# A change to a kernel

A Trainium2 kernel in raw Bass. Each change is traced through the code before it is run; then its result is given, and at the end why.

## The inputs

From the reference program:

~~~python
D_MODEL = 1024
BATCH = 1
SEQ = 1024
DEPTH = 1
RWKV_HEAD = 64
D_RWKV = D_MODEL // 2
N_RWKV_HEADS = D_RWKV // RWKV_HEAD
DECAY_LORA = 64
AAA_LORA = 64
GATE_LORA = 160
LN_X_EPS = 64e-5
D_CONV = D_MODEL // 2
CONV_WIDTH = 3
N_MEM = 256
N_XHEADS = 4
XHEAD_DIM = D_MODEL // N_XHEADS
D_FF = 4 * D_MODEL
RMS_EPS = 1e-6
SPLITS = (D_RWKV, D_RWKV, D_RWKV, DECAY_LORA, AAA_LORA, GATE_LORA,
          D_CONV, D_CONV, D_CONV,
          D_MODEL, D_MODEL)
D_IN = sum(SPLITS)
RWKV_COLS = 3 * D_RWKV + DECAY_LORA + AAA_LORA + GATE_LORA
CHUNK = 64
SB_BLOCK = 128
EPS = 1e-6
DN_HEADS = 4
DN_DK = 128
DN_DV = 128
DN_CONV = 4
SB_HEADS = 8
SB_DH = 64
DN_WIDTH = DN_HEADS * DN_DV
SB_WIDTH = SB_HEADS * SB_DH
N_BRANCH = 2
A_QKV1 = 2 * DN_HEADS * DN_DK + DN_WIDTH
A_Z1 = A_QKV1 + DN_WIDTH
A_B1 = A_Z1 + DN_HEADS
A_A1 = A_B1 + DN_HEADS
B_QKV1 = A_A1 + 3 * SB_WIDTH
B_Z1 = B_QKV1 + SB_WIDTH
G1 = B_Z1 + N_BRANCH * D_MODEL
PROJ_WIDTH = G1
_drawn_inputs = setup_inputs
def setup_inputs(seed=0):
    out = dict(first_inputs(seed))
    for name, value in second_inputs(seed + 1).items():
        if name != "x":
            out[name + "_2"] = value
    return out
def setup_inputs(seed=0):
    import zlib
    import numpy as np
    out = dict(_drawn_inputs(seed))
    spreads = {}
    factors = {'b_gate': 8.0,
     'w_lora_w': 8.0,
     'a0': 5.452,
     'k_k': 3.851,
     'k_a': 3.616,
     'ln_x_w': 3.795,
     'ln_x_b': 8.0,
     'norm_xattn': 8.0,
     'norm_mem': 6.83,
     'norm_gain_2': 4.627,
     'b_gate_2': 8.0,
     'dn_out_gain_2': 8.0,
     'sb_q_gain_2': 8.0,
     'sb_k_gain_2': 8.0}
    for name, (base, spread) in spreads.items():
        noise = np.random.default_rng([zlib.crc32(name.encode()), seed]).standard_normal(out[name].shape)
        drawn = base * np.exp(spread * noise) if base else spread * noise
        out[name] = __import__('jax').numpy.asarray(drawn.astype(out[name].dtype))
    for name, factor in factors.items():
        out[name] = (out[name] * factor).astype(out[name].dtype)
    return out
~~~

## The kernel

This version passes the check below. Parts that the changes do not touch are left out, as marked.

~~~python
from contextlib import ExitStack
import concourse.bass as bass
from concourse import mybir
F32 = mybir.dt.float32
F32R = mybir.dt.float32r
ALU = mybir.AluOpType
ACT = mybir.ActivationFunctionType
AX_X = mybir.AxisListType.X
P = 128
SEQ = 1024
HALF = 512
D = 1024
KT = D // P
# ... lines 14 to 30 left out
def wait(eng, sem, value):
    if not (isinstance(value, int) and value <= 0):
        eng.wait_ge(sem, value)
def apart(c, eng):
    eng.sem_inc(c.passed, 1)
class Steps:
    def __init__(self, sem):
        self.sem, self.total, self.shift = sem, 0, 0
    def mark(self, ins):
        ins.then_inc(self.sem, 1)
        self.total += 1
        return self.total + self.shift
    def wait(self, eng, value=None):
        wait(eng, self.sem, self.total + self.shift if value is None else value)
# ... lines 45 to 56 left out
def first(i):
# ... lines 58 to 135 left out
    def multiply_early(self, pe, parts, hi, lo, before, banks=None):
# ... lines 137 to 174 left out
    def subtract(self, eng, beside=None):
# ... lines 176 to 201 left out
class LateNorm:
    def __init__(self, c, name, weights, dst, gain=None):
        self.c, self.name, self.weights, self.dst = c, name, weights, dst
        self.gain = (lambda k: vec(c, gain, k)) if gain else (lambda k: c.both_gains[:, k:k + 1])
# ... lines 206 to 208 left out
    def begin(self):
        self.rounded, self.split, self.squared, self.added = (self.c.sem(f"{self.name}_{n}")
                                                              for n in ("rounded", "split", "squared", "added"))
        self.totalled, self.summed, self.made = (self.c.sem(f"{self.name}_{n}") for n in ("totalled", "summed", "made"))
    def round(self, act, k):
        c = self.c
        act.activation(self.dst[0][:, k], c.x[:, k], ACT.Copy, scale=self.gain(k)).then_inc(self.rounded, 1)
    def square(self, act, k, n=0, scale=1.0):
        if k > 1:
            act.wait_ge(self.added, len(self.sq) * (k - 2) + n + 1)
        act.activation(self.sq[n] if k else self.acc[n], self.c.x[:, k], ACT.Square, scale=scale).then_inc(self.squared, 1)
# ... lines 220 to 228 left out
    def dve_add(self, dve, k):
        each = len(self.sq)
        for n in range(each):
            dve.wait_ge(self.squared, each * k + n + 1)
            if k > 1:
                dve.wait_ge(self.added, each * (k - 2) + n + 1)
            dve.tensor_tensor(self.acc[n], self.acc[n], self.sq[n], ALU.add).then_inc(self.added, 1)
# ... lines 236 to 240 left out
    def act_root(self, act):
        act.wait_ge(self.summed, 1)
        act.activation(self.factor[:], self.c.ps[:, 4:6].rearrange("p b n -> p (b n)"), ACT.Sqrt, bias=self.c.eps[:, 0:1],
                       scale=1.0 / D).then_inc(self.made, 1)
    def dve_total(self, dve):
        dve.wait_ge(self.squared, KT)
        dve.wait_ge(self.added, KT - 2)
        dve.tensor_tensor(self.acc[0], self.acc[0], self.sq[0], ALU.add).then_inc(self.totalled, 1)
# ... lines 249 to 251 left out
class LateNorms(LateNorm):
# ... lines 253 to 264 left out
    def square(self, act, k, n=0, scale=1.0):
        if k > 1:
            act.wait_ge(self.added, 2 * (k - 2) + n + 1)
        act.activation(self.squares(n, k) if k else self.acc[n], self.c.x[:, k], ACT.Square, scale=scale).then_inc(self.squared, 1)
    def dve_add(self, dve, k):
        for n in range(2):
            dve.wait_ge(self.squared, 2 * k + n + 1)
            if k > 1:
                dve.wait_ge(self.added, 2 * (k - 2) + n + 1)
            dve.tensor_tensor(self.acc[n], self.acc[n], self.squares(n, k), ALU.add).then_inc(self.added, 1)
    def banks_free(self, pe):
        pe.wait_ge(self.added, 2 * (self.IN_BANKS - 1))
# ... lines 277 to 279 left out
    def dve_total(self, dve):
        for n in range(2):
            dve.wait_ge(self.squared, 2 * (KT - 1) + n + 1)
            dve.wait_ge(self.added, 2 * (KT - 3) + n + 1)
            dve.tensor_tensor(self.acc[n], self.acc[n], self.squares(n, KT - 1), ALU.add).then_inc(self.added, 1)
        dve.wait_ge(self.added, 2 * (KT - 1))
        dve.scalar_tensor_tensor(out=self.acc[1], in0=self.acc[0], scalar=EPS, in1=self.acc[1], op0=ALU.mult,
                                 op1=ALU.add).then_inc(self.totalled, 1)
    def act(self, act, k):
# ... lines 289 to 291 left out
        self.square(act, k)
        self.square(act, k, 1, vec(self.c, "norm_final", k))
class Core:
    pass
def open_core(nc, ctx, dram):
# ... lines 297 to 302 left out
    def sem(name):
        c.stage_sems.append(ctx.enter_context(nc.semaphore(name)))
        return c.stage_sems[-1]
    c.sem = sem
    c.x = sb("x_t", [P, KT, SEQ])
    c.h_base = (nc.sbuf_base + 31) // 32 * 32
    c.h_hi = sb("h_hi", [P, KT, SEQ], F32R)
    c.h_lo = sb("h_lo", [P, KT, SEQ], F32R)
    c.w_raw = sb("w_raw", [P, 3, KT, P])
    c.w_base = (nc.sbuf_base + 31) // 32 * 32
# ... lines 313 to 320 left out
    c.lower = sb("lower", [P, P])
    c.level_t = sb("level_t", [P, P])
    c.eps = sb("eps", [P, 6])
    c.both_gains = sb("both_gains", [P, KT])
    c.lmid = sb("lmid", [P, CT, CHUNKS + 1])
# ... lines 326 to 332 stand in the diff
    c.tiles, c.loads = 0, [0, 0, 0]
    c.a_steps, c.v_steps = Steps(c.sem("act_steps")), Steps(c.sem("dve_steps"))
    c.g_steps, c.t_steps = Steps(c.sem("pool_steps")), Steps(c.sem("pe_steps"))
    c.begun, c.passed = c.sem("ident_ready"), c.sem("waits_passed")
    c.scratch = {}
# ... lines 338 to 344 left out
def at(c, off, name, shape, dt=F32):
    return c.nc.alloc_sbuf_tensor_at(name, shape, dt, offset=(c.aux_base + 31) // 32 * 32 + off)
# ... lines 347 to 410 left out
def tile_of(src, first=0):
# ... lines 412 to 510 left out
HK = KT // 2
GROUPS = 8
class MlpStream:
# ... lines 514 to 517 left out
    def __init__(self, c):
# ... lines 519 to 526 left out
        self.rounded, self.pooled, self.used = (c.sem(f"op_{n}") for n in ("rounded", "pooled", "used"))
        self.units, self.total = KT + 8 * GROUPS, 2 * KT + self.GROUP_OPS * GROUPS
    def pair_op(self, g, q):
        return 2 * KT + self.GROUP_OPS * g + self.PAIR_OPS * q
# ... lines 531 to 570 left out
        into, sem = c.w_raw[:, unit % RAW], self.loaded[unit % RAW]
# ... lines 572 to 594 left out
    def round(self, act, o):
        if o >= self.total:
            return
        kind, unit, m, count = self.place(o)
        wait(act, self.used, o - RING + 1)
        at_unit, src = self.source(o)
        if at_unit is None:
            act.wait_ge(self.pooled, count + self.SUMS[m])
        else:
            self.wait_loaded(act, at_unit)
        act.copy(self.hi(o)[:], src).then_inc(self.rounded, 1)
# ... lines 606 to 613 left out
    def sum_into(self, pool, o, a, b, op, after):
        wait(pool, self.used, o - RING + 1)
# ... lines 616 to 635 left out
    def product(self, pe, o, out, hi, lo, start=True, stop=True, before=None):
        pe.wait_ge(self.pooled, self.ready(o))
        w_hi, w_lo = self.hi(o), self.lo(o)
        for k in range(HK):
            if before:
                before(k)
            for w, a in ((w_hi, hi), (w_hi, lo), (w_lo, hi)):
                last = pe.matmul(out, w[:, k], a(k), start=start and k == 0 and w is w_hi and a is hi,
                                 stop=stop and k == HK - 1 and w is w_lo, skip_group_check=True)
        return last
    def plain_tile(self, pe, k, banks, hi, lo, before=None):
        ps = self.c.ps
        for half in range(2):
# ... lines 649 to 651 left out
            for j in range(HK):
# ... lines 653 to 655 left out
                for w, a in ((w_hi, hi), (w_hi, lo), (w_lo, hi)):
                    for h, bank in enumerate(banks):
                        last = pe.matmul(ps[:, bank], w[:, j], a[:, at_k, h * HALF:(h + 1) * HALF],
                                         start=at_k == 0 and w is w_hi and a is hi, stop=at_k == KT - 1 and w is w_lo)
            last.then_inc(self.used, 1)
    def multiply_early(self, pe, parts, hi, lo, before, banks=None):
        self.plain_tile(pe, 0, range(2), hi, lo, before)
class MlpNorm(LateNorm):
    def __init__(self, c, aux):
        self.c, self.name = c, "norm_mlp"
        self.gain = lambda k: vec(c, "norm_mlp", k)
        self.factor = c.nc.alloc_sbuf_tensor_at("norm_mlp_factor", [P, SEQ], F32, offset=c.w_base + 4096 * RING)
        self.sq = [self.factor[:]]
        self.acc = [at(c, aux, "norm_mlp_acc", [P, SEQ])[:]]
        self.columns = at(c, aux + 4096, "norm_mlp_columns", [P, 2 * TILES])
# ... lines 671 to 677 stand in the diff
        for t in range(TILES):
            last = pe.matmul(c.ps[:, self.bank, 2 * t:2 * t + 2], self.acc[0][:, t * P:(t + 1) * P], c.ones[:, 0:2], start=True,
                             stop=True, skip_group_check=True)
        last.then_inc(self.columned, 1)
    def dve_invert(self, dve):
        dve.wait_ge(self.columned, 1)
        dve.tensor_scalar(self.columns[:], self.c.ps[:, self.bank, 0:2 * TILES], 1.0 / D, EPS, ALU.mult, ALU.add).then_inc(self.inverted, 1)
        dve.wait_ge(self.inverted, 1)
        dve.reciprocal(self.columns[:], self.columns[:]).then_inc(self.inverted, 1)
    def pe_spread(self, pe, h):
        c = self.c
        pe.wait_ge(self.inverted, 2)
        wait(pe, self.kept, h)
        for t in range(4):
            one = self.columns[:, 2 * (4 * h + t):2 * (4 * h + t) + 1].broadcast_to([P, P])
            last = pe.matmul(c.ps[:, self.bank, t * P:(t + 1) * P], one, c.ident[:], start=True, stop=True, skip_group_check=True)
        last.then_inc(self.spread, 1)
    def act_keep(self, act, h):
        act.wait_ge(self.spread, h + 1)
        act.copy(self.factor[:, h * HALF:(h + 1) * HALF], self.c.ps[:, self.bank]).then_inc(self.kept, 1)
def xo_mlp(c, s, src, late):
    nc, ps = c.nc, c.ps
    br_hi, br_lo = src
    half = [slice(0, HALF), slice(HALF, SEQ)]
    hid_hi, hid_lo = (at(c, BRANCH + 16384 * n, f"hid_{name}", [P, HK, SEQ], F32R) for n, name in enumerate(("hi", "lo")))
    rectified = at(c, BRANCH + 16384, "hid_rectified", [P, HK, SEQ])
    t3, t4 = ([at(c, 16384 * n + 8192 * m, f"mlp_t{n + 3}{'hl'[m]}", [P, HK, HALF], F32R) for m in range(2)] for n in range(2))
    t2 = [at(c, 2 * BRANCH + 8192 * m, f"mlp_t2{'hl'[m]}", [P, HK, HALF], F32R) for m in range(2)]
    norm = MlpNorm(c, 2 * BRANCH + 16384)
# ... lines 707 to 718 stand in the diff
    t1 = [lambda k, buf=buf: buf[:, k, half[1]] for buf in (c.h_hi, c.h_lo)]
    b21 = [lambda k, buf=buf: buf[:, HK + k, half[0]] for buf in (c.h_hi, c.h_lo)]
    b22 = [lambda k, buf=buf: buf[:, HK + k, half[1]] for buf in (c.h_hi, c.h_lo)]
    t2_at, t3_at, t4_at = ([lambda k, buf=buf: buf[:, k] for buf in t] for t in (t2, t3, t4))
    def down_halves(n):
# ... lines 724 to 728 left out
    with nc.Block() as block:
# ... lines 730 to 737 left out
        def _(pool):
# ... lines 739 to 745 left out
            for u in range(2):
                pool.wait_ge(s.used, s.total - 2 + u)
                late.weights.split_tile(pool, 0, u)
            late.weights.ahead = 2
        @block.tensor
        def _(pe):
            for k in range(1, KT):
                wait(pe, added, k - 1)
# ... lines 754 to 789 stand in the diff
                    for place, h in enumerate(down_halves(0)):
                        pe.wait_ge(hid_ready, done + (4, 4, 7 - h, 6 + 2 * (1 - h))[k] if k != 2 else done + (5, 7)[h])
                        for w, a in ((w_hi, hid_hi), (w_hi, hid_lo), (w_lo, hid_hi)):
                            last = pe.matmul(ps[:, bank_of(g, 0, place)], w[:, k], a[:, k, half[h]],
                                             start=k == 0 and w is w_hi and a is hid_hi, stop=k == HK - 1 and w is w_lo)
                        if k == HK - 1:
                            last.then_inc(s.used if place else half_done, 1)
            def down(g, n):
                o = s.down_op(g, n)
                for place, h in enumerate(down_halves(n)):
                    wait(pe, down_free, 16 * g + 2 * n + place - 2)
                    last = s.product(pe, o, ps[:, bank_of(g, n, place)], lambda k: hid_hi[:, k, half[h]], lambda k: hid_lo[:, k, half[h]])
                    last.then_inc(s.used if place else half_done, 1)
# ... lines 803 to 805 left out
                down_first(g)
                for n in range(1, KT):
                    down(g, n)
            late.banks_free(pe)
# ... lines 810 to 908 stand in the diff
                    s.round(act, o + 8)
                    round_hidden(p, 1, 1, 1, E)
                    s.round(act, o + 9)
                    round_hidden(p, 2, 0, 1, C)
                    s.round(act, o + 10)
                    round_hidden(p, 3, 1, 0, DD)
                for n in range(KT):
                    s.round(act, s.down_op(g, n) + 4)
# ... lines 917 to 920 left out
        def _(dve):
            v = c.v_steps
            def split_b(k):
                dve.wait_ge(h_rounded, k + 1)
                cut = half[0] if k < HK else slice(0, SEQ)
# ... lines 926 to 956 stand in the diff
                                  ALU.add).then_inc(added, 1)
# ... lines 958 to 986 stand in the diff
            def evict(p, product, k, h, bank):
                dve.wait_ge(s.used, s.pair_op(p // 2, p % 2) + product + 1)
                r = rectified[:, 2 * (p % 2) + k, half[h]]
                v.mark(dve.scalar_tensor_tensor(out=r, in0=ps[:, bank], scalar=0.0, in1=norm.factor[:, half[h]], op0=ALU.max,
                                                op1=ALU.mult))
                v.wait(dve)
                dve.scalar_tensor_tensor(out=ps[:, bank], in0=ps[:, bank], scalar=0.0, in1=r, op0=ALU.max,
                                         op1=ALU.mult).then_inc(evicted, 1)
            def split_hidden(p, n, k, h, bank):
                at_k = 2 * (p % 2) + k
# ... lines 997 to 1028 stand in the diff
                    end_fifth(p)
                    dve.wait_ge(xadded, 2 * p + 2)
                    evict(p, 4, 1, 1, E)
                    evict(p, 5, 0, 1, C)
                    split_hidden(p, 1, 1, 1, E)
                    evict(p, 6, 1, 0, DD)
                    split_hidden(p, 2, 0, 1, C)
                    split_hidden(p, 3, 1, 0, DD)
                for n in range(KT):
                    for place, h in enumerate(down_halves(n)):
                        if place:
                            dve.wait_ge(s.used, s.down_op(g, n) + 1)
# ... lines 1041 to 1043 left out
                    if g == GROUPS - 1:
                        if n:
                            late.dve_rest(dve, n - 1)
                        if n > 1:
                            late.dve_add(dve, n - 1)
            late.dve_rest(dve, KT - 1)
            late.dve_total(dve)
# ... lines 1051 to 1055 left out
DECAY = -0.6065306597126334
STORED = ["a_t", "r_t", "k_t", "b_t", "v_t", "bonus_t", "gate_t"]
class LoraTail:
    def __init__(self, c, weights):
        self.c, self.weights = c, weights
    def act_copy(self, act, plain, mu):
# ... lines 1062 to 1064 left out
        act.activation(plain[:, 1:SEQ + 1], c.ps[:, 4:6].rearrange("p b n -> p (b n)"), ACT.Copy, scale=mu).then_inc(self.copied, 1)
# ... lines 1066 to 1073 left out
def rwkv_features(c):
# ... lines 1075 to 1112 left out
    def build(scan_in, tail):
        weights.begin()
        with nc.Block() as block:
# ... lines 1116 to 1205 left out
            def _(act):
# ... lines 1207 to 1220 left out
                def copy(i, n):
                    weights.done(act, i, n)
                    if n:
                        wait(act, stored[("r_t", "v_t")[n - 1]], 16 * i)
                    act.copy(plain[n][:, 0:1], c.eps[:, 3:4]).then_inc(copied, 1)
                    act.activation(plain[n][:, 1:SEQ + 1], both(2 * n), ACT.Copy,
                                   scale=vec(c, "mu_shift", i + order[n])).then_inc(copied, 1)
                stage(0)
                tail.act_copy(act, plain[2], vec(c, "mu_shift", 14))
                for i in range(CT):
# ... lines 1231 to 1246 left out
                    act.activation(l_prev[:], l_prev[:], ACT.Exp, scale=DECAY).then_inc(exps, 1)
                    act.activation(e_neg[:], l_b[:], ACT.Exp, scale=-DECAY).then_inc(negated, 1)
                    act.wait_ge(negated, i + 1)
                    act.activation(l_b[:], l_b[:], ACT.Exp, scale=DECAY).then_inc(exps, 1)
# ... lines 1251 to 1253 left out
            def _(dve):
# ... lines 1255 to 1267 left out
                def decay(i):
# ... lines 1269 to 1282 left out
                    dve.sem_inc(decayed, 1)
                for i in range(CT):
# ... lines 1285 to 1305 left out
                    dve.sem_inc(weighed, 1)
# ... lines 1307 to 1368 left out
def inverse_pe(pe, n, products, masks, i, dve_events, banks, n_t, t, start="tt0"):
# ... lines 1370 to 1388 left out
def inverse_add_dve(dve, n, products, masks, i, pe_events, banks, t, t_t):
    dve.wait_ge(products, nth(pe_events, f"t{n}", i))
    for bank, buf, which in ((banks[1], t, 0), (banks[2], t_t, 1)):
        if which or n < LEVELS - 1:
            dst = side_of(buf[:].rearrange("p h n -> p (h n)"), n, which)
            dve.tensor_tensor(dst, dst, side_of(bank, n, which), ALU.add).then_inc(masks, 1)
# ... lines 1395 to 1433 left out
    def wait(self, eng, i):
        eng.wait_ge(self.loaded[i % 2], 64 * (i // 2 + (1 if i % 2 else 2)))
def rwkv_scan(c, following, first_in):
    nc = c.nc
    ps = c.ps
# ... lines 1439 to 1456 left out
    u, sa, state, kept = (buf(n, [P, CT, BLOCK]) for n in ("u", "sa", "state", "kept"))
# ... lines 1458 to 1480 left out
    def product(eng, name, i):
        if i >= 0:
            eng.wait_ge(products, pe_count[name, i])
# ... lines 1484 to 1486 left out
    def copy(eng, name, i):
        if i >= 0:
            eng.wait_ge(copied, act_count[name, i])
# ... lines 1490 to 1500 left out
    with nc.Block() as block:
# ... lines 1502 to 1546 left out
        def _(pool):
            pool.wait_ge(masks_in, 16)
            def keep(i, b):
                f = factor[:, b, :, i:i + 1].broadcast_to([P, CT, BLOCK])
                pool.tensor_tensor(kept[:], state[:], f, ALU.mult).then_inc(filled, 1)
            def scale(i, n):
# ... lines 1553 to 1755 left out
        def _(act):
            act.activation(factor[:], c.lend[:].rearrange("p c (n two) -> p two c n", two=2), ACT.Exp,
                           scale=DECAY).then_inc(factored, 1)
            def part(bank, cut):
                return ps[:, bank, cut].rearrange("p (c n) -> p c n", n=BLOCK)
            def whole(dst, bank):
                act.copy(dst[:], ps[:, bank].rearrange("p (c b n) -> p b c n", b=2, n=BLOCK)).then_inc(copied, 1)
# ... lines 1763 to 1882 left out
BRANCH = KT * SEQ * 4
def place(buf, i, h):
    return buf[:, bass.ds(i, 1), h * HALF:(h + 1) * HALF].rearrange("p a n -> p (a n)")
class RwkvOutput:
# ... lines 1887 to 1918 left out
    def act_after(self, act, i, h):
        act.wait_ge(self.summed, i * 4 + (2 * h + 2))
        wait(act, self.made, i * 2 + h)
        act.activation(self.root[:], self.c.ps[:, 5], ACT.Sqrt, bias=self.c.eps[:, 1:2], scale=1.0 / HEAD).then_inc(self.rooted, 1)
# ... lines 1923 to 1984 left out
        v.mark(dve.scalar_tensor_tensor(out=o, in0=o, scalar=vec(c, "dn_out_gain_2"), in1=self.root[:],
                                        op0=ALU.mult, op1=ALU.mult))
# ... lines 1987 to 1998 left out
        self.copied, self.product, self.ended, self.made, self.rounded, self.split = (
            c.sem(f"conv_{n}") for n in ("copied", "product", "ended", "made", "rounded", "split"))
# ... lines 2001 to 2065 left out
def gates(c, name, w_in, first_column, bias):
# ... lines 2067 to 2071 left out
    def build(side, sig, after=None, late=None, following=lambda sp, weights: None):
# ... lines 2073 to 2082 left out
        with nc.Block() as block:
# ... lines 2084 to 2180 left out
            def _(dve):
                def evict(i, u):
                    weights.done(dve, i, u)
                    wait(dve, gated, i * per + u)
                    apart(c, dve)
                    dve.tensor_tensor(fresh[:], c.ps[:, 2 * (u % 2):2 * (u % 2) + 2].rearrange("p b n -> p (b n)"), factor[:],
                                      ALU.mult).then_inc(freed, 1)
# ... lines 2188 to 2200 left out
def merge(c, name, w_a, w_b):
# ... lines 2202 to 2209 left out
    def build(following):
# ... lines 2211 to 2215 left out
        scaled, made = ([c.sem(f"{name}_{n}{h}") for h in range(2)] for n in ("scaled", "made"))
        rounded, split = ([c.sem(f"{name}_{n}{h}") for h in range(2)] for n in ("rounded", "split"))
        with nc.Block() as block:
# ... lines 2219 to 2246 left out
            def _(pe):
# ... lines 2248 to 2262 left out
                def banks(last):
                    for h in range(2):
                        pe.wait_ge(scaled[h], 2 * KT if last else 2 * KT - 2)
# ... lines 2266 to 2304 left out
class Vectors:
# ... lines 2306 to 2310 left out
    def pieces(self, group):
        d = self.c.dram
        for name, n in VECTORS:
# ... lines 2314 to 2331 left out
            for k, (at_row, src) in enumerate(parts):
                done = 0
                while done < src.shape[0]:
# ... lines 2335 to 2337 left out
                    first = k * 64 if name.startswith("sb_") else 0
# ... lines 2339 to 2345 left out
class Start:
# ... lines 2347 to 2375 left out
        def keep(buf, pattern, base, mult, op=ALU.is_ge, fill=0.0):
# ... lines 2377 to 2417 left out
    def square(self, act, t):
        act.wait_ge(self.x_in[t], 16)
        wait(act, self.squared, t - 1)
        act.activation(self.junk[t % 2][:], self.xin[:, t], ACT.Square, accum_out=self.sums[:, t:t + 1]).then_inc(self.squared, 1)
# ... lines 2422 to 2433 left out
    def copy(self, dve, t):
        c = self.c
        dve.wait_ge(self.turned, t + 1)
        dst = c.x[:, :, (t - 2) * P:(t - 1) * P] if t > 1 else self.mem_t[:, :, t * P:(t + 1) * P]
        dve.tensor_copy(dst, c.ps[:, 2 * (t % 2):2 * (t % 2) + 2, :].rearrange("p b (k n) -> p (b k) n", n=P)).then_inc(self.copied, 1)
# ... lines 2439 to 2451 left out
class MemoryKeys:
# ... lines 2453 to 2470 left out
        half, k = divmod(j, KT)
# ... lines 2472 to 2480 left out
    def round(self, act, j):
        act.wait_ge(self.loaded[j % self.RAW], 16 * (j // self.RAW + 1))
        wait(act, self.done, j - 2)
        act.copy(self.hi[j % 3][:], self.raw[j % self.RAW][:]).then_inc(self.rounded, 1)
# ... lines 2485 to 2489 left out
        c, (half, k) = self.c, divmod(j, KT)
# ... lines 2491 to 2515 left out
class MixNorm:
# ... lines 2517 to 2521 left out
        self.rooted, self.made, self.spread, self.kept = (c.sem(f"mix_{n}") for n in ("rooted", "factor", "spread", "kept"))
        self.scaled, self.rounded, self.split = (c.sem(f"mix_{n}") for n in ("scaled", "rounded", "split"))
# ... lines 2524 to 2547 left out
    def scale(self, dve, k):
# ... lines 2549 to 2555 left out
    def round(self, act, k):
        act.wait_ge(self.scaled, k + 1)
        act.copy(self.c.h_hi[:, k], self.whole[k % 2][:]).then_inc(self.rounded, 1)
# ... lines 2559 to 2562 left out
def start_to_loras(c):
# ... lines 2564 to 2566 left out
    norm = MixNorm(c, start)
# ... lines 2568 to 2766 left out
    ps = c.ps
# ... lines 2768 to 2879 left out
SB_HEAD = 64
# ... lines 2881 to 2947 left out
def second_projections(c, late):
# ... lines 2949 to 2979 left out
    gain = dict(sq="sb_q_gain_2", sk="sb_k_gain_2")
# ... lines 2981 to 3004 left out
    with nc.Block() as block:
# ... lines 3006 to 3135 left out
        def _(act):
# ... lines 3137 to 3140 left out
            act.activation(late.factor[:], c.ps[:, 6:8].rearrange("p b n -> p (b n)"), ACT.Sqrt, bias=c.eps[:, 5:6],
                           scale=1.0 / D).then_inc(factor_made, 1)
            act.activation(late.root[:], c.ps[:, 4:6].rearrange("p b n -> p (b n)"), ACT.Sqrt, bias=c.eps[:, 0:1],
                           scale=1.0 / D).then_inc(root_made, 1)
# ... lines 3145 to 3170 left out
            def root_of(m, i):
                act.wait_ge(summed, nth(NORM, m, i))
                wait(act, normed, nth(NORM, m, i) - 1)
                act.activation(root[:], c.ps[:, 4:6].rearrange("p b n -> p (b n)"), ACT.Sqrt,
                               bias=c.eps[:, 4:5] if m == "sq" else c.eps[:, 0:1],
                               scale=1.0 / SB_HEAD if m == "sk" else 1.0).then_inc(rooted, 1)
# ... lines 3177 to 3232 left out
        def _(dve):
# ... lines 3234 to 3277 left out
            def taps(n, i):
# ... lines 3279 to 3282 left out
                for tap in (3, 2, 1, 0):
                    scale = vec(c, "conv_w_2", i + (tap * 3 * CT + conv_row[n]))
# ... lines 3285 to 3287 left out
                    else:
                        v.wait(dve)
                        ins = dve.scalar_tensor_tensor(out=dst, in0=src, scalar=scale, in1=dst, op0=ALU.mult, op1=ALU.add)
# ... lines 3291 to 3367 left out
def delta_rule(c, following):
    nc = c.nc
    ps = c.ps
# ... lines 3371 to 3401 left out
    state, kept = (buf(n, [P, 2, 2, P]) for n in ("state", "kept"))
# ... lines 3403 to 3409 left out
    w_base = 20480
# ... lines 3411 to 3431 left out
    def product(eng, name, j):
        if j >= 0:
            eng.wait_ge(products, pe_count[name, j])
# ... lines 3435 to 3437 left out
    def copy(eng, name, j):
        if j >= 0:
            eng.wait_ge(copied, act_count[name, j])
# ... lines 3441 to 3952 left out
def stick_breaking(c, following, inputs):
# ... lines 3954 to 3981 left out
    made, scored, kept, scanned, weighted = (c.sem(f"sb_{n}") for n in ("made", "scored", "kept", "scanned", "weighted"))
# ... lines 3983 to 3986 left out
    ps = c.ps
# ... lines 3988 to 4189 left out
    gate(side, sig, after=ShortConv(c, side, merge_weights))
# ... lines 4191 to 4221 left out
~~~

## The check

Each version is built for the chip and then run in the instruction-level simulator with its race detector on. The run must end, and the outputs must be finite and agree with the reference within bounds. A version can fail by a data race, a semaphore race, a deadlock, NaN or inf, wrong values, a read of memory that it has not written, or a refusal by the build. The simulator fills memory that was never written with NaN and refuses most reads of bytes that still belong to an earlier tile. The race detector takes semaphore waits and drains, with what follows from them, as order. Queue order serves between TensorE's matmuls and transposes, except in the row-tile case below; on another engine it does not order a compute instruction's write after an earlier compute instruction's read, whatever the distance. It also counts as data races, when nothing orders them, two engines on one PSUM bank and 32-partition quadrant, reads included; two matmuls from different row tiles of one tiling mode into one bank and quadrant; and two Pool instructions in which different Q7 cores both read or both write the same 16 partitions, the cores being counted from each operand's start partition. A wait on an engine's compute instruction covers its earlier compute instructions. Most reads of SBUF or PSUM bytes last written under another tensor's name are refused, padding included.

## Change 1, to the kernel above

~~~diff
--- before.py
+++ after.py
@@ -326,7 +326,7 @@
     c.lend = sb("lend", [P, CT, CHUNKS])
     c.decay_col, c.step_col = (sb(n, [P, TILES, DN_HEADS]) for n in ("decay_col", "step_col"))
     c.half_decay, c.half_beta = (sb(n, [P, CHUNKS, DN_HEADS // 2]) for n in ("half_decay", "half_beta"))
-    c.aux_base = nc.sbuf_base
+    c.aux_base = c.w_base + (nc.sbuf_base - c.w_base + 2047) // 2048 * 2048
     c.ps = ctx.enter_context(nc.psum_tensor("ps", [P, 8, HALF], F32))
     c.w_loaded = [c.sem(f"w_loaded{s}") for s in range(3)]
     c.w_rounded, c.w_split, c.tile_done = c.sem("w_rounded"), c.sem("w_split"), c.sem("tile_done")
@@ -671,7 +671,7 @@
         self.squared, self.added, self.totalled = (c.sem(f"norm_mlp_{n}") for n in ("squared", "added", "totalled"))
         self.columned, self.inverted, self.spread, self.kept = (
             c.sem(f"norm_mlp_{n}") for n in ("columned", "inverted", "spread", "kept"))
-        self.bank = 7
+        self.bank = 5
     def pe_columns(self, pe):
         c = self.c
         pe.wait_ge(self.totalled, 1)
@@ -707,12 +707,18 @@
     kept_fifth = at(c, 2 * BRANCH + 16384, "mlp_fifth", [P, HALF])
     assert c.aux_base + 32 + 2 * BRANCH + 16384 + 4096 + 8 * TILES <= 229376
     gain = norm.gain
-    A, B, C, DD, E = range(5)
-    added, diffed, zed, formed = (c.sem(f"xo_{n}") for n in ("added", "diffed", "zed", "formed"))
-    h_rounded, h_split, t_rounded, t_split = (c.sem(f"mlp_{n}") for n in ("h_rounded", "h_split", "t_rounded", "t_split"))
+    added, diffed = c.sem("xo_added"), c.sem("xo_diffed")
+    h_rounded, h_split = c.sem("mlp_h_rounded"), c.sem("mlp_h_split")
+    zed = {n: c.sem(f"mlp_t{n}_begun") for n in (2, 3)}
+    formed = {n: c.sem(f"mlp_t{n}_formed") for n in (2, 3, 4)}
+    t_rounded = {n: c.sem(f"mlp_t{n}_rounded") for n in (1, 2, 3, 4)}
+    t_split = {n: c.sem(f"mlp_t{n}_split") for n in (1, 2, 3, 4)}
     xcopied, xadded = c.sem("mlp_xcopied"), c.sem("mlp_xadded")
     evicted, hid_rounded, hid_ready = c.sem("hid_evicted"), c.sem("hid_rounded"), c.sem("hid_ready")
     half_done, down_free = c.sem("down_half_done"), c.sem("down_free")
+    def banks(p):
+        return ((0, 1, 3, 6, 2), (4, 1, 0, 3, 7))[p] if p < 2 else (0, 1, 2, 3, 4)
+    t2_bank, t3_bank = (6, 7, 5, 4), (6, 7, 6, 7)
     def fifth(p):
         return kept_fifth[:] if p else rectified[:, HK - 1, half[1]]
     b11 = [lambda k, buf=buf: buf[:, k, half[0]] for buf in (c.h_hi, c.h_lo)]
@@ -754,36 +760,39 @@
                 s.plain_tile(pe, k, (2 * (k % 2), 2 * (k % 2) + 1), br_hi, br_lo)
             def pair(g, q):
                 p, o = 2 * g + q, s.pair_op(g, q)
-                def after_split(sem, first):
+                A, B, C, DD, E = banks(p)
+                def after_split(sem, first=0):
                     return (lambda k: pe.wait_ge(sem, first + k + 1)) if p == 0 else None
-                if p:
+                if p == 0:
+                    pe.wait_ge(added, KT - 1)
+                if p > 1:
                     pe.wait_ge(hid_ready, 4 * p - 3)
-                else:
-                    pe.wait_ge(added, KT - 1)
-                s.product(pe, o, ps[:, A], *b11, before=after_split(h_split, 0)).then_inc(s.used, 1)
-                wait(pe, hid_ready, 4 * p - 2)
-                s.product(pe, o + 1, ps[:, E], *t1, before=after_split(t_split, 0)).then_inc(s.used, 1)
+                s.product(pe, o, ps[:, A], *b11, before=after_split(h_split)).then_inc(s.used, 1)
+                if p == 0:
+                    pe.wait_ge(added, KT)
+                if p == 1:
+                    norm.pe_spread(pe, 0)
+                if p > 1:
+                    pe.wait_ge(hid_ready, 4 * p - 2)
+                s.product(pe, o + 1, ps[:, E], *t1, before=after_split(t_split[1])).then_inc(s.used, 1)
+                if p == 1:
+                    norm.pe_spread(pe, 1)
                 pe.wait_ge(xcopied, 3 * p + 1)
-                s.product(pe, o + 2, ps[:, B], *t2_at, start=False, before=after_split(t_split, HK)).then_inc(s.used, 1)
+                s.product(pe, o + 2, ps[:, B], *t2_at, start=False, before=after_split(t_split[2])).then_inc(s.used, 1)
                 s.product(pe, o + 3, ps[:, A], *b21, start=False, before=after_split(h_split, HK)).then_inc(s.used, 1)
+                pe.wait_ge(xadded, 2 * p + 1)
+                s.product(pe, o + 4, ps[:, B], *t3_at, start=False, before=after_split(t_split[3])).then_inc(s.used, 1)
+                s.product(pe, o + 5, ps[:, C], *b22, start=False).then_inc(s.used, 1)
+                pe.wait_ge(xcopied, 3 * p + 3)
+                s.product(pe, o + 6, ps[:, DD], *t4_at, start=False, before=after_split(t_split[4])).then_inc(s.used, 1)
                 if p == 0:
                     norm.pe_columns(pe)
-                pe.wait_ge(xadded, 2 * p + 1)
-                s.product(pe, o + 4, ps[:, B], *t3_at, start=False, before=after_split(t_split, 2 * HK)).then_inc(s.used, 1)
-                if p == 0:
-                    norm.pe_spread(pe, 0)
-                s.product(pe, o + 5, ps[:, C], *b22, start=False).then_inc(s.used, 1)
-                if p == 0:
-                    norm.pe_spread(pe, 1)
-                pe.wait_ge(xcopied, 3 * p + 3)
-                s.product(pe, o + 6, ps[:, DD], *t4_at, start=False, before=after_split(t_split, 3 * HK)).then_inc(s.used, 1)
             def down_first(g):
                 o, done = s.down_op(g, 0), 8 * g
                 pe.wait_ge(s.pooled, s.ready(o))
                 for place in range(2):
                     wait(pe, down_free, 16 * g + place - 2)
                 if g == 0:
-                    pe.wait_ge(t_split, 4 * HK)
                     pe.wait_ge(norm.kept, 2)
                 w_hi, w_lo = s.hi(o), s.lo(o)
                 for k in range(HK):
@@ -810,99 +819,109 @@
             late.weights.multiply_early(pe, [([ps[:, 0], ps[:, 1]], range(KT))], *late.dst, lambda k: pe.wait_ge(late.split, k + 1))
         @block.scalar
         def _(act):
-            def form_bank(k):
-                return 6 + k % 2
-            def scaled(k, bank):
-                act.activation(ps[:, bank], c.x[:, k, half[1]], ACT.Copy, scale=gain(k)).then_inc(zed, 1)
-            def round_t2(k):
-                act.wait_ge(formed, k + 1)
-                act.copy(t2[0][:, k], ps[:, form_bank(k)]).then_inc(t_rounded, 1)
+            def scaled(n, j, bank):
+                act.activation(ps[:, bank], c.x[:, HK + j, half[1]], ACT.Copy, scale=gain(HK + j)).then_inc(zed[n], 1)
+            def round_t(n, t, j, bank):
+                act.wait_ge(formed[n], j + 1)
+                act.copy(t[0][:, j], ps[:, bank]).then_inc(t_rounded[n], 1)
+            def round_t2(j):
+                round_t(2, t2, j, t2_bank[j])
+            def round_t3(j):
+                round_t(3, t3, j, t3_bank[j])
+            def round_t4(j):
+                round_t(4, t4, j, t2_bank[j])
+            def scaled_t3(j):
+                if j < 2:
+                    act.wait_ge(t_split[4], j + 1)
+                else:
+                    act.wait_ge(t_split[3], j - 1)
+                scaled(3, j, t3_bank[j])
+            def seed_u(p):
+                A, B, C, DD, E = banks(p)
+                act.wait_ge(s.used, s.pair_op(p // 2, p % 2) + 1)
+                wait(act, xadded, 2 * p)
+                act.copy(ps[:, B], ps[:, A]).then_inc(xcopied, 1)
             s.round(act, RING)
             for k in range(KT):
                 if k:
                     s.round(act, 2 * k + 4)
                     s.round(act, 2 * k + 5)
+                if k == KT - 1:
+                    act.wait_ge(s.used, 2 * KT)
+                    round_t4(0)
+                    round_t4(1)
                 act.wait_ge(added, k + 1)
                 if k < HK:
                     act.activation(c.h_hi[:, k, half[0]], c.x[:, k, half[0]], ACT.Copy, scale=gain(k)).then_inc(h_rounded, 1)
                     act.wait_ge(diffed, k + 1)
-                    act.activation(c.h_hi[:, k, half[1]], ps[:, 4 + k % 2], ACT.Copy, scale=gain(k)).then_inc(t_rounded, 1)
+                    act.activation(c.h_hi[:, k, half[1]], ps[:, 4 + k % 2], ACT.Copy, scale=gain(k)).then_inc(t_rounded[1], 1)
                 else:
-                    wait(act, t_split, k - 1 if k >= HK + 2 else 0)
-                    scaled(k, form_bank(k))
+                    j = k - HK
+                    wait(act, t_split[1], HK if j >= 2 else 0)
+                    scaled(2, j, t2_bank[j])
                     act.activation(c.h_hi[:, k], c.x[:, k], ACT.Copy, scale=gain(k)).then_inc(h_rounded, 1)
-                    if k > HK:
-                        round_t2(k - HK - 1)
-                norm.square(act, k)
-            round_t2(HK - 1)
-            def seed_u(p):
-                act.wait_ge(s.used, s.pair_op(p // 2, p % 2) + 1)
-                wait(act, xadded, 2 * p)
-                act.copy(ps[:, B], ps[:, A]).then_inc(xcopied, 1)
+                    if k == KT - 1:
+                        seed_u(0)
+                    round_t2(j)
+                if k < KT - 1:
+                    norm.square(act, k)
             def keep_fifth(p):
+                A, B, C, DD, E = banks(p)
                 act.wait_ge(s.used, s.pair_op(p // 2, p % 2) + 2)
                 wait(act, xadded, 2 * p)
                 act.copy(fifth(p), ps[:, E]).then_inc(xcopied, 1)
             def seed_last(p):
+                A, B, C, DD, E = banks(p)
                 act.wait_ge(s.used, s.pair_op(p // 2, p % 2) + 5)
+                if p == 0:
+                    act.wait_ge(t_split[3], HK - 1)
                 wait(act, hid_ready, 4 * p)
                 act.copy(ps[:, DD], ps[:, B]).then_inc(xcopied, 1)
             def round_hidden(p, n, k, h, bank):
                 act.wait_ge(evicted, 4 * p + n + 1)
                 act.copy(hid_hi[:, 2 * (p % 2) + k, half[h]], ps[:, bank]).then_inc(hid_rounded, 1)
-            def begin_third(k):
-                wait(act, t_split, 2 * HK + k - 1 if k > 1 else k * (HK + 3))
-                scaled(HK + k, 5 + k % 2)
-            def begin_fourth(k):
-                act.wait_ge(t_split, 2 * HK + k + 3 if k < 2 else 3 * HK + k - 1)
-                scaled(HK + k, 5 + k % 2)
-            def round_third(k):
-                act.wait_ge(formed, HK + k + 1)
-                act.copy(t3[0][:, k], ps[:, 5 + k % 2]).then_inc(t_rounded, 1)
-            def round_fourth(k):
-                act.wait_ge(formed, 2 * HK + k + 1)
-                act.copy(t4[0][:, k], ps[:, 5 + k % 2]).then_inc(t_rounded, 1)
-            o = s.pair_op(0, 0)
-            seed_u(0)
+            o, o1 = s.pair_op(0, 0), s.pair_op(0, 1)
+            scaled_t3(0)
+            scaled_t3(1)
+            keep_fifth(0)
             s.round(act, o + 4)
-            keep_fifth(0)
             s.round(act, o + 5)
-            begin_third(0)
-            begin_third(1)
-            for k in range(HK):
-                round_third(k)
-                if k + 2 < HK:
-                    begin_third(k + 2)
+            round_t3(0)
+            round_t3(1)
+            scaled_t3(2)
+            scaled_t3(3)
+            round_t4(2)
+            round_t3(2)
+            round_t3(3)
             s.round(act, o + 6)
-            begin_fourth(0)
-            begin_fourth(1)
-            round_fourth(0)
-            begin_fourth(2)
+            round_t4(3)
             seed_last(0)
+            norm.square(act, KT - 1)
+            for m in (7, 8, 9, 10):
+                s.round(act, o + m)
+            seed_u(1)
             norm.act_keep(act, 0)
-            round_fourth(1)
-            begin_fourth(3)
-            s.round(act, o + 7)
-            round_fourth(2)
-            round_fourth(3)
+            round_hidden(0, 0, 0, 0, banks(0)[0])
+            s.round(act, o1 + 4)
             norm.act_keep(act, 1)
-            s.round(act, o + 8)
-            round_hidden(0, 0, 0, 0, A)
-            s.round(act, o + 9)
-            round_hidden(0, 1, 1, 1, E)
-            round_hidden(0, 2, 0, 1, C)
-            s.round(act, o + 10)
-            round_hidden(0, 3, 1, 0, DD)
+            keep_fifth(1)
+            round_hidden(0, 1, 1, 0, banks(0)[3])
+            s.round(act, o1 + 5)
+            round_hidden(0, 2, 1, 1, banks(0)[4])
+            s.round(act, o1 + 6)
+            round_hidden(0, 3, 0, 1, banks(0)[2])
             for g in range(GROUPS):
                 for q in range(2):
                     p, o = 2 * g + q, s.pair_op(g, q)
                     if p == 0:
                         continue
-                    seed_u(p)
-                    s.round(act, o + 4)
-                    keep_fifth(p)
-                    s.round(act, o + 5)
-                    s.round(act, o + 6)
+                    A, B, C, DD, E = banks(p)
+                    if p > 1:
+                        seed_u(p)
+                        s.round(act, o + 4)
+                        keep_fifth(p)
+                        s.round(act, o + 5)
+                        s.round(act, o + 6)
                     round_hidden(p, 0, 0, 0, A)
                     s.round(act, o + 7)
                     seed_last(p)
@@ -926,31 +945,30 @@
                 dve.scalar_tensor_tensor(out=c.h_lo[:, k, cut], in0=c.x[:, k, cut], scalar=gain(k), in1=c.h_hi[:, k, cut].bitcast(F32),
                                          op0=ALU.mult, op1=ALU.subtract).then_inc(h_split, 1)
             def split_t1(k):
-                dve.wait_ge(t_rounded, k + 1)
+                dve.wait_ge(t_rounded[1], k + 1)
                 dve.scalar_tensor_tensor(out=c.h_lo[:, k, half[1]], in0=ps[:, 4 + k % 2], scalar=gain(k),
-                                         in1=c.h_hi[:, k, half[1]].bitcast(F32), op0=ALU.mult, op1=ALU.subtract).then_inc(t_split, 1)
+                                         in1=c.h_hi[:, k, half[1]].bitcast(F32), op0=ALU.mult, op1=ALU.subtract).then_inc(t_split[1], 1)
             def less(k, h, bank):
-                v.mark(dve.scalar_tensor_tensor(out=ps[:, bank], in0=c.x[:, k, half[h]], scalar=gain(k), in1=ps[:, bank],
-                                                op0=ALU.mult, op1=ALU.subtract))
+                return dve.scalar_tensor_tensor(out=ps[:, bank], in0=c.x[:, k, half[h]], scalar=gain(k), in1=ps[:, bank],
+                                                op0=ALU.mult, op1=ALU.subtract)
+            def form_t2(j):
+                dve.wait_ge(zed[2], j + 1)
+                v.mark(less(j, 1, t2_bank[j]))
                 v.wait(dve)
-            def form_t2(k):
-                dve.wait_ge(zed, k + 1)
-                less(k, 1, 6 + k % 2)
-                less(k, 0, 6 + k % 2)
-                dve.sem_inc(formed, 1)
-            def form_t3(k):
-                dve.wait_ge(zed, HK + k + 1)
-                less(k, 1, 5 + k % 2)
-                dve.sem_inc(formed, 1)
-            def form_t4(k):
-                dve.wait_ge(zed, 2 * HK + k + 1)
-                less(k, 1, 5 + k % 2)
-                less(k, 0, 5 + k % 2)
-                less(HK + k, 0, 5 + k % 2)
-                dve.sem_inc(formed, 1)
-            def split_t(t, n, k, bank):
-                dve.wait_ge(t_rounded, HK * n + k + 1)
-                dve.tensor_tensor(t[1][:, k], ps[:, bank], t[0][:, k].bitcast(F32), ALU.subtract).then_inc(t_split, 1)
+                less(j, 0, t2_bank[j]).then_inc(formed[2], 1)
+            def form_t3(j):
+                dve.wait_ge(zed[3], j + 1)
+                less(j, 1, t3_bank[j]).then_inc(formed[3], 1)
+            def form_t4(j):
+                dve.wait_ge(t_split[2], j + 1)
+                less(HK + j, 0, t2_bank[j]).then_inc(formed[4], 1)
+            def split_t(n, t, j, bank):
+                dve.wait_ge(t_rounded[n], j + 1)
+                dve.tensor_tensor(t[1][:, j], ps[:, bank], t[0][:, j].bitcast(F32), ALU.subtract).then_inc(t_split[n], 1)
+            def split_t4(j):
+                split_t(4, t4, j, t2_bank[j])
+            def split_t3(j):
+                split_t(3, t3, j, t3_bank[j])
             for k in range(KT):
                 dve.wait_ge(s.used, 2 * k + 2)
                 dve.tensor_tensor(c.x[:, k], c.x[:, k], ps[:, 2 * (k % 2):2 * (k % 2) + 2, :].rearrange("p b n -> p (b n)"),
@@ -958,29 +976,31 @@
                 if k < HK:
                     dve.wait_ge(added, k + 1)
                     dve.tensor_tensor(ps[:, 4 + k % 2], c.x[:, k, half[1]], c.x[:, k, half[0]], ALU.subtract).then_inc(diffed, 1)
-                if k:
-                    split_b(k - 1)
-                    if k <= HK:
-                        split_t1(k - 1)
-                    else:
-                        form_t2(k - 1 - HK)
-                        if k > HK + 1:
-                            split_t(t2, 1, k - 2 - HK, 6 + k % 2)
-                if k > 1:
+                    split_b(k)
+                    split_t1(k)
+                else:
+                    j = k - HK
+                    if k == KT - 1:
+                        split_t4(0)
+                    form_t2(j)
+                    if k == KT - 1:
+                        split_t4(1)
+                    split_b(k)
+                    split_t(2, t2, j, t2_bank[j])
+                    if k < KT - 1:
+                        form_t4(j)
+                if 1 < k < KT - 1:
                     norm.dve_add(dve, k - 1)
-            form_t2(HK - 1)
-            split_b(KT - 1)
-            split_t(t2, 1, HK - 2, 6)
-            split_t(t2, 1, HK - 1, 7)
-            norm.dve_total(dve)
             def add_fifth(p):
                 o = s.pair_op(p // 2, p % 2)
-                wait(dve, hid_ready, 4 * p - 1)
+                A, B, C, DD, E = banks(p)
+                wait(dve, hid_ready, 4 * p - 1 if p > 1 else p)
                 dve.wait_ge(s.used, o + 3)
                 dve.wait_ge(xcopied, 3 * p + 2)
                 dve.tensor_tensor(ps[:, C], ps[:, B], fifth(p), ALU.add).then_inc(xadded, 1)
             def end_fifth(p):
                 o = s.pair_op(p // 2, p % 2)
+                A, B, C, DD, E = banks(p)
                 dve.wait_ge(s.used, o + 5)
                 dve.wait_ge(xcopied, 3 * p + 3)
                 dve.tensor_tensor(ps[:, E], ps[:, B], fifth(p), ALU.add).then_inc(xadded, 1)
@@ -997,32 +1017,44 @@
                 dve.wait_ge(hid_rounded, 4 * p + n + 1)
                 dve.tensor_tensor(hid_lo[:, at_k, half[h]], ps[:, bank], hid_hi[:, at_k, half[h]].bitcast(F32),
                                   ALU.subtract).then_inc(hid_ready, 1)
+            A, B, C, DD, E = banks(0)
             form_t3(0)
             form_t3(1)
-            split_t(t3, 2, 0, 5)
+            split_t3(0)
+            add_fifth(0)
+            split_t3(1)
             form_t3(2)
-            split_t(t3, 2, 1, 6)
-            add_fifth(0)
             form_t3(3)
-            split_t(t3, 2, 2, 5)
+            split_t3(2)
+            split_t3(3)
+            form_t4(KT - 1 - HK)
+            split_t4(2)
+            split_t4(3)
+            norm.dve_add(dve, KT - 2)
+            norm.dve_total(dve)
+            end_fifth(0)
             norm.dve_invert(dve)
-            split_t(t3, 2, 3, 6)
-            form_t4(0)
-            form_t4(1)
-            split_t(t4, 3, 0, 5)
-            form_t4(2)
-            split_t(t4, 3, 1, 6)
-            form_t4(3)
-            split_t(t4, 3, 2, 5)
-            split_t(t4, 3, 3, 6)
+            dve.wait_ge(norm.kept, 1)
+            evict(0, 3, 0, 0, A)
+            evict(0, 6, 1, 0, DD)
+            split_hidden(0, 0, 0, 0, A)
+            dve.wait_ge(norm.kept, 2)
+            dve.wait_ge(xadded, 2)
+            evict(0, 4, 1, 1, E)
+            evict(0, 5, 0, 1, C)
+            split_hidden(0, 1, 1, 0, DD)
+            add_fifth(1)
+            split_hidden(0, 2, 1, 1, E)
+            split_hidden(0, 3, 0, 1, C)
             dve.tensor_tensor(c.both_gains[:], c.vec[:, c.col["norm_final"]:c.col["norm_final"] + KT],
                               c.vec[:, c.col["norm_gain_2"]:c.col["norm_gain_2"] + KT], ALU.mult).then_inc(late.gains, 1)
             for g in range(GROUPS):
                 for q in range(2):
                     p = 2 * g + q
                     if p == 0:
-                        dve.wait_ge(norm.kept, 2)
-                    if p:
+                        continue
+                    A, B, C, DD, E = banks(p)
+                    if p > 1:
                         add_fifth(p)
                     evict(p, 3, 0, 0, A)
                     split_hidden(p, 0, 0, 0, A)
~~~

### Trace

1. Hunks in order.
- `open_core`: `c.aux_base` becomes `c.w_base` plus a multiple of 2048.
- `MlpNorm`: `bank` goes from 7 to 5.
- `xo_mlp` head: `zed`, `formed`, `t_rounded` and `t_split` become dictionaries (13 semaphores for 4). `banks(p)` gives A..E = 0,1,3,6,2 for p=0, 4,1,0,3,7 for p=1, else 0..4. `t2_bank` is 6,7,5,4 and `t3_bank` is 6,7,6,7.
- PE `pair`: new waits; `pe_columns` after product 6; `pe_spread` moves into pair 1. `down_first` loses its `t_split` wait.
- ACT and DVE: t4 is formed from t2 in the same bank; pair 0 and the head of pair 1 are scheduled by hand; hidden order of pair 0 is A, DD, E, C.

2. Is t4 still the same value? `scaled(2, j, ..)` puts g·x[4+j,h1]. The two `less` calls give gx[j,0] − gx[j,1] + gx[4+j,1] = t2. `form_t4` gives gx[4+j,0] − t2, which is what the removed three `less` calls gave. t3 keeps gx[j,1] − gx[4+j,1]. The algebra is unchanged.

3. Banks 4 and 5 for k<4: `diffed` writes 4+k%2 and `split_t1(k)` reads it. The write at k+2 follows `dve.wait_ge(added, k + 1)` on a later DVE add, so the read two trips earlier is covered. ACT writes bank 5 (j=2) and 4 (j=3) after `wait(act, t_split[1], HK ...)`.

4. In-place use of t2 banks. `form_t4(j)` overwrites what `split_t(2..)` read; `dve.wait_ge(t_split[2], j + 1)` orders it, and `t_rounded[2]` covers ACT's read. Bank 6 sequence: t2[0], t4[0], t3[0] (wait `t_split[4]` 1), t3[2] (wait `t_split[3]` 1), then DD by `seed_last(0)` (wait `t_split[3]` 3). Bank 7: t3[1] after `t_split[4]` 2, t3[3] after `t_split[3]` 2. All ordered.

5. Do t4 and t3 overwrite the operands of `plain_tile`? They lie at offsets 0 to 32768. `act.wait_ge(s.used, 2 * KT)` precedes `round_t4(0)`, and the DVE add at k=7 waits for used 16 before `split_t4(0)`. No plain tile is open by then.

6. Head of pair 0. Product 0 into bank 0 waits `added` 7, so tile 6's banks 0,1 are read. Product 1 into bank 2 waits `added` 8. `seed_u(0)` sits in ACT's k=7 trip and waits used 17; product 0 needs only h_split 1..4 and weights already rounded (through op 19), so ACT is not waiting on itself. DVE then waits `t_rounded[2]` 4, which ACT issues next.

7. Middle. ACT: t3(0), t3(1) seeds, keep_fifth(0) (used 18), rounds o+4, o+5, round_t3(0), (1). DVE: form, form, split_t3(0), add_fifth(0) (used o+3, xcopied 2), split_t3(1), form 2, form 3. ACT seeds 2 and 3 need `t_split[3]` 1 and 2; both come first. `form_t4(3)` precedes ACT's `round_t4(3)` requirement, since ACT has already rounded t3(2), t3(3). No cycle.

8. Squares. Loop trips k=2..6 run `dve_add(1..5)`; `dve_add(6)` follows later. ACT's `square(7)` needs norm added 6 and stands after `seed_last(0)`, which needs product 4 and so t_split[3]=4, already given. `dve_total` then meets squared 8, added 6.

9. `pe_columns` writes bank 5: `totalled` comes after `split_t4(2)` in DVE order, which covers its last reader. Product 0 of pair 1 into bank 4 follows on PE and inherits the order with `split_t4(3)`. Product 1 into bank 7 follows `inverted` 2. The removed `pe.wait_ge(t_split, 4 * HK)` is replaced by this chain.

10. Cycle through the spreads? `pe_spread(1)` needs kept 1. ACT reaches `act_keep(0)` after `seed_u(1)`: used o1+1 and xadded 2, both earlier. `round_hidden(0,0..)` needs evicted 1, for which DVE waits only kept 1. Op o1+4 needs earlier `used` counts. `act_keep(1)` then meets spread 2. It closes.

11. Ring rounds keep the order o+4..o+10, then o1+4..o1+6. RING is not printed; w_base+4096·RING against the 20480 seen elsewhere and the 2k+4 pattern suggest 5. Then o+10 needs used o+6, product 5, which does not need ACT's later work.

12. Pair 1 banks. B=1: `seed_u(1)` waits xadded 2, covering `end_fifth(0)`, and its xcopied 3 covers `seed_last(0)`. C=0: `add_fifth(1)` waits hid_ready 1, the split of bank 0, plus xcopied 5. DD=3: `seed_last(1)` waits hid_ready 4. xadded runs 1,2,3,4 and xcopied 1..6 in the awaited order.

13. Fifth buffers. `kept_fifth` shares bytes with `norm.acc`; `keep_fifth(1)` follows `act_keep(1)`, hence the columns. `rectified[:, 3, half[1]]` is rewritten by `evict(1, 4, ..)` after `dve.wait_ge(xadded, 2)`. `factor` shares bytes with `sq`; spread follows totalled.

14. Hidden order of pair 0 is A(0,0), DD(1,0), E(1,1), C(0,1); ACT and DVE agree. `down_first` waits `done + 4` for k=0 and 1, so the order does not matter. Pair 1 keeps A,E,C,DD, matching 5,7 and 8,6.

15. Does bank 7 as E of pair 1 meet a down output? `bank_of` is left out. The wait `16 * g + 2 * n + place - 2` fits three banks 5,6,7 in turn. If the first two are 5 and 6, bank 7 comes after `down_first` has waited hid_ready 8. If bank 7 were first, only 4 would be waited. Not decidable from printed lines, though E=7 and norm bank 5 with kept 2 suit the first reading.

16. Product 6 of pair 0 accumulates with `start=False` onto an ACT seed in bank 6. The Trainium skill's PSUM page says such a matmul adds only where the written bit is set, and ACT does not set it. Banks 1 and 3 get bits from `plain_tile`; pair 1's 0, 1, 3 have them too. Bank 6 relies on an earlier stage whose last matmul filled all 512 columns. Those lines are left out; the stages before work mostly in 512-column pieces. This is the weakest access, left open.

17. Space: x, h_hi, h_lo and w_raw take 98304+12288 = 110592 bytes. The assert permits aux_base up to 229376−86112 = 143264, or 32672 past w_base if nothing precedes x; a rounded offset up to 30720 passes. The total of lines 313 to 320 is not printed, so the sum stays open. Nine more semaphores against the 256 on the core, of which some are reserved: the count is not printed. Operands: each `less` has one PSUM input; legal.

18. Weighing: every printed ordering closes, with no wait cycle. The riskiest new access is bank 6 as DD, where `act.wait_ge(t_split[3], HK - 1)` closes the race, and only its inherited bits stay unseen. Wrong values there, or a bank clash with `bank_of`, are possible but unshown. The forecast is a pass.

Verdict before the run: it passes the check (chance of passing: 77 in 100).

### Result

The version passed the check.

## Why change 1 passed

A near version deadlocked:

~~~text
DeadlockException: Deadlock detected!
simulate(): machine quiescent with 8 timeline(s) still parked — deadlock:
  Core 0: ACT waits for DVE, DVE waits for ACT.
  The program has branches, so an instruction said to be still to come may never run.
  Core 0: ACT is stuck at I-15244 (Activation, kernel.py:219): norm_mlp_added (Sem179) is 5 and must be >= 6. DVE I-16197 (TensorTensor, kernel.py:235) would add 1, but comes 2 instructions after I-16194, where DVE is stuck.
  Core 0: DVE is stuck at I-16194 (TensorTensor, kernel.py:967): mlp_t4_rounded (Sem220) is 3 and must be >= 4. ACT I-15249 (TensorCopy, kernel.py:826) would add 1, but comes 3 instructions after I-15244, where ACT is stuck.
[cut]
~~~

From that version to this one:

~~~diff
--- before.py
+++ after.py
@@ -894,8 +894,8 @@
             round_t3(2)
             round_t3(3)
-            norm.square(act, KT - 1)
             s.round(act, o + 6)
             round_t4(3)
             seed_last(0)
+            norm.square(act, KT - 1)
             for m in (7, 8, 9, 10):
                 s.round(act, o + m)
~~~

The place most easily broken is the last square of the norm on the scalar engine. `norm.square(act, KT - 1)` opens with `act.wait_ge(self.added, len(self.sq) * (k - 2) + n + 1)`, which is 6 for k = 7 with one square buffer. The vector engine's loop supplies only five adds, `dve_add(1)` to `dve_add(5)`. The sixth, `norm.dve_add(dve, KT - 2)`, stands after `split_t4(3)`, and `split_t4(3)` waits for `t_rounded[4]` to reach 4. Only `round_t4(3)` gives that fourth count.

This version issues `round_t4(3)`, then `seed_last(0)`, then the square, so the add can be reached. `seed_last(0)` waits for product 4 and `t_split[3]`, neither of which needs the sixth add.

The near version put the square before `round_t4(3)`. The message shows both halves: ACT at I-15244 has `norm_mlp_added` 5 and needs 6, while DVE at I-16194 has `mlp_t4_rounded` 3 and needs 4. Each missing increment comes later on the other stuck engine (I-16197 and I-15249). The rule comes from the code and the message: an instruction queued behind a blocked wait cannot supply what that wait's partner needs.

The trace in hindsight. Step 8 decided it: five adds from the loop, 6 required, the square after `seed_last(0)`. It never says that the sixth add sits behind `split_t4(3)`, which needs `round_t4(3)`, so the tightest order is placed but not explained. Step 18 names bank 6 as riskiest instead.

One false step. Step 10 says "DVE waits only kept 1"; `evict(0, 3, ...)` also waits for `s.used` at `o + 4`, count 20, which pair 0 has already supplied.

Steps 11, 15, 16 and 17 lean on left-out lines. The pass settles, for the simulator, the `bank_of` clash, bank 6's written bits, the space and the semaphore count. Bank 6's bits on a chip: not run.

To carry over. When a hand-written schedule on two engines is reordered, take each moved wait, find the instruction that supplies its last increment, and check that nothing ahead of that supplier waits for something now issued after the moved wait.
